# A change to a kernel

A Trainium2 kernel in raw Bass. Each change is traced through the code before it is run; then its result is given, and at the end why.

## The inputs

From the reference program:

~~~python
D_MODEL = 1024
BATCH = 1
SEQ = 512
DEPTH = 2
GRID_W = 64
CTX_LEN = 256
N_MIXERS = 4
EPS = 1e-6
ROPE_BASE = 10000.0
FOURIER_GROUPS = 8
DIFF_HEADS = 8
DIFF_HEAD_DIM = 64
DIFF_Q_BLOCK = 128
SSD_D_INNER = 2 * D_MODEL
SSD_HEAD_DIM = 64
SSD_HEADS = SSD_D_INNER // SSD_HEAD_DIM
SSD_STATE = 128
SSD_GROUPS = 8
SSD_CONV = 5
SSD_CONV_DIM = SSD_D_INNER + 2 * SSD_GROUPS * SSD_STATE
SSD_IN_DIM = SSD_D_INNER + SSD_CONV_DIM + 2 * SSD_HEADS
HGRN_HEAD_DIM = 128
HGRN_HEADS = D_MODEL // HGRN_HEAD_DIM
SCAN_CHUNK = 64
PEER_HEADS = 8
PEER_N_KEYS = 128
PEER_EXPERTS = PEER_N_KEYS ** 2
PEER_KEY_DIM = 256
PEER_TOPK = 16
PEER_BLOCK = 128
kernel_name = "hybrid_prefix_dit_fnet_diffattn_ssd_hgrn2_peer"
_drawn_inputs = setup_inputs
def setup_inputs(seed: int = 0) -> dict:
    key = jax.random.key(seed)
    ks = iter(jax.random.split(key, 40))
    D = D_MODEL
    def nrm(shape, scale):
        return jax.random.normal(next(ks), shape, jnp.float32) * scale
    def n_of(kind):
        return len(range(kind, DEPTH, N_MIXERS))
    nA, nB, nC, nD = n_of(0), n_of(1), n_of(2), n_of(3)
    dt0 = jnp.exp(jax.random.uniform(next(ks), (nC, 2, SSD_HEADS), jnp.float32,
                                     math.log(1e-3), math.log(1e-1)))
    return {
        "x": nrm((BATCH, SEQ, D), 1.0),
        "c": nrm((BATCH, D), 1.0),
        "ctx": nrm((BATCH, CTX_LEN, D), 1.0),
        "c_ctx": nrm((D,), 1.0),
        "w_mod": nrm((DEPTH, D, 6 * D), 0.5 * D ** -0.5),
        "b_mod": nrm((DEPTH, 6 * D), 0.02),
        "norm_g": 1.0 + nrm((DEPTH, 2, D), 0.02),
        "four_w_out": nrm((nA, D, D), D ** -0.5),
        "diff_w_in": nrm((nB, D, 3 * D), D ** -0.5),
        "diff_lam": nrm((nB, 4, DIFF_HEAD_DIM), 0.1),
        "diff_norm_g": 1.0 + nrm((nB, 2 * DIFF_HEAD_DIM), 0.02),
        "diff_w_out": nrm((nB, D, D), D ** -0.5),
        "ssd_w_in": nrm((nC, D, SSD_IN_DIM), D ** -0.5),
        "ssd_conv_w": nrm((nC, SSD_CONV, SSD_CONV_DIM), SSD_CONV ** -0.5),
        "ssd_conv_b": nrm((nC, SSD_CONV_DIM), 0.02),
        "ssd_a_log": jnp.log(jax.random.uniform(next(ks), (nC, 2, SSD_HEADS), jnp.float32, 1.0, 16.0)),
        "ssd_dt_bias": dt0 + jnp.log(-jnp.expm1(-dt0)),
        "ssd_d": 1.0 + nrm((nC, SSD_HEADS), 0.1),
        "ssd_norm_g": 1.0 + nrm((nC, SSD_D_INNER), 0.02),
        "ssd_w_out": nrm((nC, SSD_D_INNER, D), SSD_D_INNER ** -0.5),
        "hgrn_w_in": nrm((nD, D, 5 * D), D ** -0.5),
        "hgrn_lb": nrm((DEPTH, D), 0.1),
        "hgrn_norm_g": 1.0 + nrm((nD, D), 0.02),
        "hgrn_w_out": nrm((nD, D, D), D ** -0.5),
        "peer_wq": nrm((DEPTH, D, PEER_HEADS * PEER_KEY_DIM), D ** -0.5),
        "peer_keys": nrm((DEPTH, PEER_HEADS, 2, PEER_N_KEYS, PEER_KEY_DIM // 2), (PEER_KEY_DIM // 2) ** -0.5),
        "peer_u": nrm((DEPTH, PEER_EXPERTS, D), D ** -0.5),
        "peer_v": nrm((DEPTH, PEER_EXPERTS, D), 0.25),
        "final_g": 1.0 + nrm((D,), 0.02),
    }
def setup_inputs(seed=0):
    import zlib
    import numpy as np
    out = dict(_drawn_inputs(seed))
    spreads = {}
    factors = {'norm_g': 5.468, 'diff_lam': 2.69, 'diff_norm_g': 24.586, 'final_g': 7.412}
    for name, (base, spread) in spreads.items():
        noise = np.random.default_rng([zlib.crc32(name.encode()), seed]).standard_normal(out[name].shape)
        drawn = base * np.exp(spread * noise) if base else spread * noise
        out[name] = __import__('jax').numpy.asarray(drawn.astype(out[name].dtype))
    for name, factor in factors.items():
        out[name] = (out[name] * factor).astype(out[name].dtype)
    return out
~~~

## The kernel

This version passes the check below. Parts that the changes do not touch are left out, as marked.

~~~python
import math
import concourse.bass as bass
from concourse import mybir
P = 128
D = 1024
KD = D // P
SEQ, CTX = 512, 256
LT, CT = SEQ // P, CTX // P
NT = LT + CT
GRID_W = 64
GROUPS = 8
HEADS, HEAD_DIM = 8, 64
ROPE_BASE = 10000.0
PEER_HEADS = 8
N_KEYS = 128
EXPERTS = N_KEYS * N_KEYS
TOPK = 16
EPS = 1e-6
LAM_INIT = 0.8 - 0.6 * 0.7408182206817179
SLOTS = 8
BATCH = 2
BATCHES = TOPK // BATCH
AHEAD_UNITS = 20
# ... lines 24 to 26 left out
EARLY = 4
LATE = 12 - EARLY
IN_STEPS = 5
LATE_SUMS = [1] * 11 + [0, 6, 4, 1, 1, 1]
X_AT = 0
MOD2_AT = 6144
H_AT = 18432
# ... lines 34 to 54 stand in the diff
LATE_ONES1_AT = 16384
# ... lines 56 to 82 left out
PHT_AT = 14336
# ... lines 84 to 91 left out
KEYS_AT = 18152
# ... lines 93 to 96 left out
LAST_G_AT = 9216
# ... lines 98 to 104 stand in the diff
    PS = nc.alloc_psum_tensor("ps", [P, 8 * 512], F32)
    def at(off, *shape):
        n = 1
        for s in shape:
            n *= s
        v = A[:, off:off + n]
        if len(shape) == 2:
            v = v.rearrange("p (a b) -> p a b", b=shape[1])
        if len(shape) == 3:
            v = v.rearrange("p (a b c) -> p a b c", b=shape[1], c=shape[2])
        return v
    def bank(b, n=512):
        return PS[:, b * 512:b * 512 + n]
    X = at(X_AT, NT, D)
# ... lines 119 to 133 left out
    def sem(name):
        if name not in sems:
            sems[name] = nc.alloc_semaphore(name)
        return sems[name]
    def wait(eng, name, value):
        if not (isinstance(value, int) and value <= 0):
            eng.wait_ge(sem(name), value)
# ... lines 141 to 144 left out
    def late_place(i, ch, s):
        kind, half = ch // 2, ch % 2
# ... lines 147 to 149 left out
    def late_bank(i, j, s):
        if i == 0:
            return bank(4 + s)
# ... lines 153 to 162 stand in the diff
        return at((F_LATE_ACC_AT + 1024 * (j % 2) if i == 0 else LATE_A1_AT + 512 * (j % 2)) + 512 * s, 512)
# ... lines 164 to 167 left out
    def late_tables(eng, i):
        n = f"m{i}_late_"
        eng.dma_start(late_gain(i), norm_g[i:i + 1, 1, :].to_broadcast([P, D])).then_inc(sem(n + "bias"), 16)
        for kind in range(2, 6):
            for s in range(late_streams(i)):
                place = (at((F_GA1_AT if i == 0 else A_GA1_AT) + s * D, D) if kind == 2
                         else mod_row(MOD2_AT, kind % 3, s))
                eng.dma_start(place, b_mod[i:i + 1, kind * D:(kind + 1) * D].to_broadcast([P, D])
                              ).then_inc(sem(n + "bias"), 16)
    def late_load(eng, i, first=0, end=2 * LATE):
# ... lines 178 to 184 stand in the diff
        n = f"m{i}_late_"
        j, k0 = q // 2, q % 2 * (KD // 2)
        w = late_weights(i, q)
        dve.wait_ge(*late_landed(i, q))
        if q % 2 == 0:
            wait(dve, n + "spread", j - 1)
        for k in range(KD // 2):
            for s in range(late_streams(i)):
                a, c = late_acc(i, j, s), silu_c[:, k0 + k, s:s + 1]
                if k0 + k == 0:
                    last = nc.vector.tensor_scalar(a, w[:, k, :], c, None, ALU.mult)
                else:
                    last = nc.vector.scalar_tensor_tensor(out=a, in0=w[:, k, :], scalar=c, in1=a,
                                                          op0=ALU.mult, op1=ALU.add)
            if k < KD // 2 - 1:
                dve.drain()
        last.then_inc(sem(n + "used"), 1)
        last = dve.drain()
        if q % 2:
            last.then_inc(sem(n + "sum"), 1)
# ... lines 205 to 224 left out
        last = dve.drain()
        if k == KD - 1:
            last.then_inc(sem("m1_late_sum"), 1)
    def late_spread(pe, i, j):
        n = f"m{i}_late_"
        pe.wait_ge(sem(n + "sum"), j + 1)
        wait(pe, n + "read", j)
        for s in range(late_streams(i)):
            last = nc.tensor.matmul(late_bank(i, j, s), late_ones(i), late_acc(i, j, s), start=True, stop=True)
        last.then_inc(sem(n + "spread"), 1)
    def late_out(dve, i, j):
        n = f"m{i}_late_"
        ch = EARLY + j
        if j == 0:
            dve.wait_ge(sem(n + "bias"), 16 * (1 + 4 * late_streams(i)))
        dve.wait_ge(sem(n + "spread"), j + 1)
        for s in range(late_streams(i)):
            last = nc.vector.tensor_tensor(late_place(i, ch, s), late_place(i, ch, s), late_bank(i, j, s), ALU.add)
        last.then_inc(sem(n + "read"), 1)
        if ch // 2 == 4:
            dve.drain()
            for s in range(late_streams(i)):
                nc.vector.scalar_tensor_tensor(out=late_place(i, ch, s), in0=late_place(i, ch, s), scalar=1.0,
                                               in1=late_gain(i)[:, ch % 2 * 512:(ch % 2 + 1) * 512],
                                               op0=ALU.add, op1=ALU.mult)
    ORDER = list(range(NT))
    f_cols = at(F_COLS_AT, 3 * GROUPS)
    f_scale = at(F_COLS_AT + 24, GROUPS, 2)
# ... lines 253 to 265 stand in the diff
    def f_row(ch):
        return at(F_ROW_AT + 512 * ch, 512)[0:2, :]
# ... lines 268 to 278 stand in the diff
            sp.dma_start(at(F_WMOD_AT + 4096 * ch, 4096), w_mod0[ch]).then_inc(sem(f"mod_w{ch}"), 16)
# ... lines 280 to 283 left out
        sp.dma_start(f_ident, ident).then_inc(sem("e0_tables"), 16)
        sp.dma_start(at(SMALL_AT + 340, TOPK), iota).then_inc(sem("e0_tables"), 16)
        sp.dma_start(f_cols, cols[0]).then_inc(sem("f_cols_in"), 16)
        weights_in(1)
# ... lines 288 to 304 stand in the diff
        act.wait_ge(sem("eps"), 1)
        for lo, hi in ((0, LT), (LT, NT)):
            for t in range(lo, hi):
# ... lines 308 to 310 left out
            nc.scalar.activation(rstd[:, lo:hi], ssq[:, lo:hi], ACT.Sqrt, scale=1.0 / D, bias=eps
                                 ).then_inc(sem("f_rms"), 1)
# ... lines 313 to 342 stand in the diff
        nc.vector.memset(pick, 0.0)
# ... lines 344 to 346 left out
        for lo, hi in ((0, LT), (LT, NT)):
            for t in range(lo, hi, 2):
                dve.wait_ge(sem(f"x_in{t // 2}"), 16)
            dve.wait_ge(sem("f_rms"), 1 if lo == 0 else 2)
            nc.vector.reciprocal(rstd[:, lo:hi], rstd[:, lo:hi])
            dve.drain()
            half = (hi - lo) // 2
# ... lines 354 to 369 left out
            last.then_inc(sem("f_norm"), 1)
# ... lines 371 to 380 left out
        last.then_inc(sem("m0_part"), 1)
# ... lines 382 to 389 left out
        nc.vector.scalar_tensor_tensor(out=f_scale, in0=f_scale, scalar=1.0,
                                       in1=f_cols[:, 2 * GROUPS:3 * GROUPS].unsqueeze(2).to_broadcast([P, GROUPS, 2]),
                                       op0=ALU.add, op1=ALU.mult)
# ... lines 393 to 417 stand in the diff
            pe.wait_ge(sem(f"mod_w{ch}"), 16)
            wait(pe, "m0_row", ch - 1)
            end = KD // 2 if ch == EARLY - 1 else KD
# ... lines 421 to 424 left out
        def columns(ch):
            pe.wait_ge(sem("m0_row"), ch + 1)
            for b in range(4):
# ... lines 428 to 430 left out
                if ch == EARLY - 1:
                    if b == 0:
                        pe.wait_ge(sem("m0_part"), 1)
                    for s in range(2):
                        last = nc.tensor.matmul(f_cols_ps[:, o:o + 2], f_part(s)[:, b * P:(b + 1) * P],
                                                pick[:, 2 * s:2 * s + 2], start=False, stop=(s == 1))
# ... lines 437 to 461 stand in the diff
        product(1)
# ... lines 463 to 467 left out
        columns(2)
        columns(3)
        pe.wait_ge(sem("dft_in"), 48)
        pe.wait_ge(sem("f_norm"), 1)
        token_transform(0)
# ... lines 473 to 492 stand in the diff
    QT = at(A_QT_AT, LT, HEADS, P)
    a_cols = at(A_COLS_AT, 3 * KD)
# ... lines 495 to 516 left out
        return at(A_HT_AT[t] if t in FIRST else A_XN2_AT if t == FIFTH else A_HT2_AT, KD, P)
    def steps_through(c):
        return sum(1 for a, _ in STEPS[:N_FIRST] if a <= c)
    def turned(i):
        return sum(1 for c, _ in STEPS[:i] if c < 8)
# ... lines 522 to 582 left out
    def token_out(act, i, t, ps):
        act.wait_ge(sem("a_tr"), i + 1)
        s = t // LT
        for k in range(KD):
            last = nc.scalar.activation(a_tokens(t)[:, k, :], ps[:, k * P:(k + 1) * P], ACT.Identity,
                                        scale=a_scale[:, k, s:s + 1], bias=a_shift[:, k, s:s + 1])
# ... lines 589 to 640 left out
        cos = rope_sb[:, t, 0:1, :].to_broadcast([P, 4, 64])
# ... lines 642 to 646 left out
        sin = rope_sb[:, t, 1, :].rearrange("p (a b f) -> p a b f", a=2, b=2)
# ... lines 648 to 660 left out
        return sum(len(places(v)[0]) for v in range(SIDE + 3, u)) + n
# ... lines 662 to 724 left out
    scale = float(HEAD_DIM) ** -0.5
# ... lines 726 to 899 left out
    def attention_act(act, first_tile, second_copy):
# ... lines 901 to 907 left out
        def exponentials(i):
            act.wait_ge(sem("t_max"), i + 1)
            wait(act, "t_diff", i - 1)
            for c in range(2):
                last = nc.scalar.activation(prob(i)[:, c, :], score_ps(i)[:, c * K:(c + 1) * K], ACT.Exp,
                                            scale=scale,
                                            bias=neg_max[:, 2 * (i % 2) + c:2 * (i % 2) + c + 1],
# ... lines 915 to 1015 left out
    def square_roots(dve, first, end):
        mine = slice(HEADS * first, HEADS * end)
# ... lines 1018 to 1020 left out
        dve.wait_ge(sem("t_sum"), end)
        dve.drain()
        nc.vector.scalar_tensor_tensor(out=roots[:, mine], in0=sums, scalar=1.0 / P,
                                       in1=root_eps[:, mine], op0=ALU.mult, op1=ALU.add).then_inc(sem("t_root"), 1)
    def attention_finish(dve, m):
# ... lines 1026 to 1030 left out
        nc.vector.tensor_tensor(X[:, m, :], X[:, m, :], tmp, ALU.add).then_inc(sem("t_done"), 1)
# ... lines 1032 to 1039 stand in the diff
        past = layer * NT * PEER_HEADS * TOPK // SLOTS
        hT = at(PHT_AT, KD, P)
# ... lines 1042 to 1049 left out
        keys = at(KEYS_AT, 2 * PEER_HEADS * N_KEYS)
# ... lines 1051 to 1057 stand in the diff
        top = small[:, 0:32]
        top_i = small[:, 32:64].bitcast(U32)
        best = small[:, 64:80]
# ... lines 1061 to 1063 left out
        part = small[:, 176:208]
        shifted = small[:, 208:224]
        expo = small[:, 224:240]
        total = small[:, 240:241]
        rtotal = small[:, 241:242]
        dots = small[:, 308:324]
# ... lines 1070 to 1072 left out
        s1 = small[:, 357:358]
        q_ps, qT_ps = bank(2, 256), bank(2)[:, 256:512]
        def alone(r):
# ... lines 1076 to 1133 left out
        def key_product(pe, r):
# ... lines 1135 to 1139 left out
            table = at(A_KEYS0_AT + 256 * r, 256) if alone(r) else keys[:, head * 256:(head + 1) * 256]
# ... lines 1141 to 1190 left out
            nc.vector.tensor_scalar(shifted, best, best[:, 0:1], None, ALU.subtract).then_inc(S("best"), 1)
# ... lines 1192 to 1202 left out
        def expert_numbers(dve, r):
# ... lines 1204 to 1215 left out
            nc.vector.scalar_tensor_tensor(out=idx_sb[:, r % AHEAD_UNITS, :], in0=part[:, 0:16], scalar=float(N_KEYS),
                                           in1=part[:, 16:32], op0=ALU.mult, op1=ALU.add).then_inc(S("idx"), 1)
        def gates(dve, r):
# ... lines 1219 to 1221 left out
            nc.vector.tensor_scalar(gate_sb[:, r % AHEAD_UNITS, :], expo, rtotal, None, ALU.mult).then_inc(S("gates"), 1)
            dve.drain()
# ... lines 1224 to 1234 stand in the diff
            nc.scalar.activation(r1, s1, ACT.Sqrt, scale=1.0 / D, bias=eps).then_inc(S("rms"), 1)
        def norm_dve(dve, t):
# ... lines 1237 to 1242 left out
            nc.vector.tensor_tensor(h_of(t), h_of(t), mod_of(t, 0), ALU.add).then_inc(S("h"), 1)
# ... lines 1244 to 1400 left out
        def act_unit(act, u):
# ... lines 1402 to 1405 left out
            for b in range(BATCHES):
                for j in range(b * BATCH, (b + 1) * BATCH):
# ... lines 1408 to 1413 left out
                    weight = nc.scalar.activation(act_out[:, j:j + 1], act_out[:, j:j + 1], ACT.Copy,
                                                  scale=gate_sb[:, u % AHEAD_UNITS, j:j + 1])
# ... lines 1416 to 1522 left out
        def load_wq(eng, h):
            eng.dma_start(at(WQ_PLACES[layer][h], 2048), peer_wq[layer, h]).then_inc(sem(f"wq{h}"), 16)
        def gathers(pool):
            for n in range(slots):
# ... lines 1527 to 1531 left out
                if layer and n == 4 * TOPK:
                    pool.wait_ge(sem("t_done"), LT)
                    load_wq(pool, 0)
                if layer and n == 3:
                    pool.wait_ge(sem("t_sum"), LT)
                if layer and n == 4:
                    W(pool, "q", 2)
# ... lines 1539 to 1546 stand in the diff
                    in_offset=bass.IndirectOffsetOnAxis(ap=idx_sb[:, u % AHEAD_UNITS, j:j + 1], axis=0)
                ).then_inc(sem(f"landed{slot_of(n)}"), 16)
        def first_layer():
            with nc.Block() as block:
                @block.sync
# ... lines 1552 to 1560 stand in the diff
                    sp.wait_ge(sem("m0_late_spread"), LATE)
# ... lines 1562 to 1564 left out
                    for e in range(4):
                        slot_free(sp, slots - SLOTS + SLOT_ORDER.index(e))
                        ring_weights_in(sp, e)
# ... lines 1568 to 1577 stand in the diff
                        late_load(pool, 1, q, q + 1)
                @block.tensor
# ... lines 1580 to 1618 stand in the diff
                        act_unit(act, u)
                @block.vector
                def _(dve):
# ... lines 1622 to 1636 stand in the diff
                        dve_unit(dve, u)
                    finish_tile(dve, tiles - 1)
        def second_layer():
            with nc.Block() as block:
                @block.sync
                def _(sp):
                    attention_sp(sp)
                    sp.dma_start(at(A_KEYS0_AT, 512), keys_t[1][:, 0:512]).then_inc(S("keys"), 16)
                    sp.wait_ge(sem("t_mix"), len(UNITS))
                    sp.dma_start(keys, keys_t[1]).then_inc(S("keys"), 16)
                    for h in range(2, 6):
                        load_wq(sp, h)
                    sp.wait_ge(sem("t_done"), LT)
# ... lines 1650 to 1657 left out
                def _(pool):
# ... lines 1659 to 1669 left out
                def _(pe):
# ... lines 1671 to 1681 left out
                def _(act):
# ... lines 1683 to 1688 left out
                def _(dve):
# ... lines 1690 to 1700 left out
def kernel(**inputs):
# ... lines 1702 to 1708 left out
    def residue(n, r):
        step = n // P
# ... lines 1711 to 1725 stand in the diff
    row = (pos // GRID_W).astype(np.float32)[:, None] * freqs
# ... lines 1727 to 1742 stand in the diff
        "keys_t": g["peer_keys"].transpose(0, 4, 1, 2, 3).reshape(2, P, -1),
# ... lines 1744 to 1750 stand in the diff
    nc = bacc.Bacc("TRN2", target_bir_lowering=False, num_devices=1, dynamic_dma_scratch_size=4096)
    t = {k: nc.dram_tensor(k, v.shape, mybir.dt.from_np(v.dtype), kind="ExternalInput").ap() for k, v in arrays.items()}
# ... lines 1753 to 1758 stand in the diff
~~~

## The check

Each version is built for the chip and then run in the instruction-level simulator with its race detector on. The run must end, and the outputs must be finite and agree with the reference within bounds. A version can fail by a data race, a semaphore race, a deadlock, NaN or inf, wrong values, a read of memory that it has not written, or a refusal by the build. The simulator fills memory that was never written with NaN and refuses most reads of bytes that still belong to an earlier tile.

## Change 1, to the kernel above

~~~diff
--- before.py
+++ after.py
@@ -34,21 +34,31 @@
 F_GAIN_AT = 12288
 F_ROW_AT = 13312
 F_AB_AT = 13312
-F_RES_AT = 13312
+F_EXTRA_AT = 13312
 F_JUNK_AT = 15360
 F_COLS_AT = 17024
 F_Z_AT = 20200
 F_Z2_AT = 26344
+F_MINUS_AT = (26344, 26856)
 F_DFT_L_AT = 27368
-F_DFT_C_AT = 28904
-F_DFT_G_AT = 29416
-F_LATE_W_AT = 29672
+F_DFT_C_AT = 28136
+F_DFT_G_AT = 28392
+F_PLUS_AT = (28800, 54224)
+F_SP64_AT = 29312
+F_LATE_W_AT = (29672, 31720, 18152)
 F_ONES_AT = 33768
+F_C64_AT = 33896
+F_SPEC_AT = 34280
 F_GA1_AT = 34536
 F_WMOD_AT = 36584
-F_YT_AT = 36584
-F_WOUT_AT = 42728
+F_LOW_AT = (50920, 42728)
+F_HIGH_AT = (44776, 38632)
+F_SUM_AT = (36584, 40680)
+F_YC_AT = 46824
+F_YS_AT = 48360
+F_W64_AT = 49896
 F_LATE_ACC_AT = 53200
+F_EVEN_AT = (55248, 55760)
 LATE_W1_AT = (44776, 46824, 12288, 14336)
 LATE_A1_AT = 7168
 LATE_G1_AT = 9216
@@ -98,7 +108,7 @@
 PERS_AT = 52968
 ARENA = 56272
 def build(nc, x, cc, w_mod0, w_early1, w_late1, b_mod, norm_g, cols, four_w, diff_w_in, diff_lam, diff_g, diff_w_out, peer_wq,
-          keys_t, experts, final_g, dft_l, dft_c, dft_g, rope, sel, ident, iota, out):
+          keys_t, experts, final_g, dft_l, dft_c, dft_g, rope, four_w64, ident, iota, out):
     F32, U32 = mybir.dt.float32, mybir.dt.uint32
     ALU, ACT, AX = mybir.AluOpType, mybir.ActivationFunctionType, mybir.AxisListType
     A = nc.alloc_sbuf_tensor("arena", [P, ARENA], F32)
@@ -153,10 +163,19 @@
         return bank(j % 2 if j < IN_STEPS - 1 else 7 if j < IN_STEPS else 4 if j == IN_STEPS else 1 if j < LATE - 1 else 5)
     def late_weights(i, q):
         if i == 0:
-            return at(F_LATE_W_AT + 2048 * (q % 2), KD // 2, 512)
+            return at(F_LATE_W_AT[late_buffer(q)], KD // 2, 512)
         return at(LATE_W1_AT[q % 4 if q < 2 * (IN_STEPS + 1) else q % 2], KD // 2, 512)
+    def late_buffer(q):
+        return q % 3 if q < 2 * (LATE - 2) else q % 2
     def late_landed(i, q):
-        return sem(f"m{i}_late_w{q % (4 if i else 2)}"), 16 * (q // (4 if i else 2) + 1)
+        if i == 0:
+            return (sem(f"m0_late_w{late_buffer(q)}"),
+                    16 * sum(1 for v in range(q + 1) if late_buffer(v) == late_buffer(q)))
+        return sem(f"m{i}_late_w{q % 4}"), 16 * (q // 4 + 1)
+    def late_buffer_free(i, q):
+        if i == 0:
+            return max([v + 1 for v in range(q) if late_buffer(v) == late_buffer(q)], default=0)
+        return q - 1 if q >= 2 * (IN_STEPS + 2) else q - 3
     def late_acc(i, j, s):
         if i == 0 and j == LATE - 1:
             return at(HNEXT_AT + 512 * s, 512)
@@ -178,7 +197,7 @@
         n = f"m{i}_late_"
         for q in range(first, end):
             chunk = (w_mod0 if i == 0 else w_late1)[(EARLY if i == 0 else 0) + q // 2]
-            wait(eng, n + "used", q - 1 if i == 0 or q >= 2 * (IN_STEPS + 2) else q - 3)
+            wait(eng, n + "used", late_buffer_free(i, q))
             eng.dma_start(late_weights(i, q).rearrange("p k n -> p (k n)"),
                           chunk[:, q % 2 * 2048:q % 2 * 2048 + 2048]).then_inc(late_landed(i, q)[0], 16)
     def late_sum(dve, i, q):
@@ -253,13 +272,17 @@
     f_shift = at(F_COLS_AT + 40, GROUPS, 2)
     f_ident = at(PIDENT_AT, P)
     f_z = [at(F_Z_AT + D * k, D) for k in range(6)] + [at(F_Z2_AT, D)]
-    f_dftL = at(F_DFT_L_AT, 6, 256)
-    f_dftC = at(F_DFT_C_AT, 2, 256)
-    f_dftG = at(F_DFT_G_AT, 2, P)
-    f_wout = at(F_WOUT_AT, 2, KD, 512)
-    YT = at(F_YT_AT, NT, GROUPS, P)
-    f_res = at(F_RES_AT, 512)
-    OUT_HALF = [(0, 0), (0, 1)] + [(t, half) for half in range(2) for t in range(1, NT)]
+    f_dftL = at(F_DFT_L_AT, 768)
+    f_dftC = at(F_DFT_C_AT, 2, P)
+    f_dftG = at(F_DFT_G_AT, 399)
+    PAIRS = ((0, 3), (1, 2), (4, 5))
+    ITEMS = [(0, 0), (0, 1), (1, 0), (2, 0), (1, 1), (2, 1)]
+    SPECIAL = {0: 0, 2: 32}
+    YC, YS = at(F_YC_AT, 4, 3 * P), at(F_YS_AT, 4, 3 * P)
+    f_c64, f_sp64 = at(F_C64_AT, 3 * P)[0:GROUPS, :], at(F_SP64_AT, 64)[0:GROUPS, :]
+    f_spec = at(F_SPEC_AT, 4, 64)
+    f_w64 = at(F_W64_AT, D)[0:GROUPS, :]
+    f_extra = at(F_EXTRA_AT, D)[0:64, :]
     f_cols_ps = bank(3, 32)
     def f_weights(ch):
         return at(F_WMOD_AT + 4096 * ch, KD, 512)
@@ -268,11 +291,31 @@
     def f_part(s):
         return at(F_JUNK_AT + 512 * s, 512)
     def f_ab(g):
-        return at(F_AB_AT + 1536 * (g % 2), 2, SEQ + CTX)
-    def f_out_ps(i):
-        return bank((0, 1, 6, 7)[i % 4])
+        return at(F_AB_AT + 768 * (g % 2), 6, P)
+    def f_con(g):
+        return bank(2)[:, 256 * (g % 2):256 * (g % 2) + 256]
+    def f_low(half):
+        return at(F_LOW_AT[half], 2048)
+    def f_high(half):
+        return at(F_HIGH_AT[half], 2048)
+    def f_sum(half):
+        return at(F_SUM_AT[half], 2048)
+    def f_even_ps(i):
+        return bank((0, 6)[i % 2])
+    def f_odd_ps(i):
+        return bank((1, 7)[i % 2])
+    def f_even(i):
+        return at(F_EVEN_AT[i % 2], 512)
+    def f_plus(i):
+        return at(F_PLUS_AT[i % 2 if i >= 2 else 0], 512)
+    def f_minus(i):
+        return at(F_MINUS_AT[i % 2], 512)
+    def f_half(i):
+        return slice(512 * ITEMS[i][1], 512 * ITEMS[i][1] + 512)
+    def f_gain(i):
+        return at(F_GA1_AT + PAIRS[ITEMS[i][0]][0] // LT * D, D)[:, f_half(i)]
+    xt = x.rearrange("(t p) d -> p t d", p=P)
     def fourier_sp(sp):
-        xt = x.rearrange("(t p) d -> p t d", p=P)
         def tiles_in(pair):
             sp.dma_start(X[:, 2 * pair:2 * pair + 2, :], xt[:, 2 * pair:2 * pair + 2, :]).then_inc(sem(f"x_in{pair}"), 16)
         def weights_in(ch):
@@ -288,17 +331,46 @@
         tiles_in(2)
         weights_in(2)
         weights_in(3)
-        sp.dma_start(at(F_DFT_L_AT, 1536), dft_l).then_inc(sem("dft_in"), 16)
-        sp.dma_start(at(F_DFT_C_AT, 512), dft_c).then_inc(sem("dft_in"), 16)
-        sp.dma_start(at(F_DFT_G_AT, 256), dft_g).then_inc(sem("dft_in"), 16)
-        late_load(sp, 0, 0, 2 * LATE)
+        sp.dma_start(at(F_DFT_L_AT, 768), dft_l).then_inc(sem("dft_in"), 16)
+        sp.dma_start(at(F_DFT_C_AT, 256), dft_c).then_inc(sem("dft_in"), 16)
+        sp.dma_start(at(F_DFT_G_AT, 399), dft_g).then_inc(sem("dft_in"), 16)
+        late_load(sp, 0, 0, 2 * (LATE - 2))
     def fourier_pool(pool):
         pool.wait_ge(sem("m0_product"), EARLY - 1)
         late_tables(pool, 0)
         pool.wait_ge(sem("m0_product"), EARLY)
+        pool.wait_ge(sem("m0_part"), 1)
         for half in range(2):
-            pool.dma_start(at(F_WOUT_AT + 4096 * half, 4096), four_w[:, half * 4096:half * 4096 + 4096]
-                           ).then_inc(sem(f"wout_in{half}"), 16)
+            for part, place in enumerate((f_low(half), f_high(half))):
+                o = 4096 * half + 2048 * part
+                pool.dma_start(place, four_w[:, o:o + 2048]).then_inc(sem(f"wout_in{half}"), 16)
+        pool.dma_start(f_w64, four_w64).then_inc(sem("wout_in1"), 16)
+        pool.wait_ge(sem("f_norm"), 2)
+        for pair in range(3):
+            pool.dma_start(X[:, 2 * pair:2 * pair + 2, :], xt[:, NT + 2 * pair:NT + 2 * pair + 2, :]
+                           ).then_inc(sem("x_again"), 16)
+        for half in range(2):
+            pool.wait_ge(sem(f"wout_in{half}"), 32 + 16 * half)
+            nc.gpsimd.tensor_tensor(f_sum(half), f_low(half), f_high(half), ALU.add)
+            pool.drain()
+            nc.gpsimd.tensor_tensor(f_high(half), f_low(half), f_high(half), ALU.subtract).then_inc(sem("f_fold"), 1)
+    def fourier_no_sine(pool):
+        pool.wait_ge(sem("f_chan_out"), 4)
+        nc.gpsimd.memset(YS[:, :, 0:1], 0.0)
+        nc.gpsimd.memset(YS[:, :, 256 + SPECIAL[2]:256 + SPECIAL[2] + 1], 0.0).then_inc(sem("f_fold"), 1)
+    def fourier_rest(pool, i):
+        pair, half = ITEMS[i]
+        pool.wait_ge(sem("f_parted"), i + 1)
+        if i == 0:
+            pool.wait_ge(sem("x_again"), 48)
+        both = ([f_plus(i)] if i >= 2 else []) + [f_minus(i)]
+        tiles = PAIRS[pair][2 - len(both):]
+        for a in both:
+            nc.gpsimd.tensor_tensor(a, a, f_gain(i), ALU.mult)
+        pool.drain()
+        for t, a in zip(tiles, both):
+            last = nc.gpsimd.tensor_tensor(X[:, t, f_half(i)], X[:, t, f_half(i)], a, ALU.add)
+        last.then_inc(sem("f_done"), 1)
     def fourier_act(act):
         act.wait_ge(sem("c_in"), 16)
         nc.scalar.activation(silu_c.rearrange("p k s -> p (k s)"), c_in, ACT.Silu).then_inc(sem("silu"), 1)
@@ -313,30 +385,44 @@
         for ch in range(EARLY):
             act.wait_ge(sem("m0_product"), ch + 1)
             nc.scalar.copy(f_row(ch), bank(6 + ch % 2)[0:2, :]).then_inc(sem("m0_row"), 1)
-        def chan_out(g):
-            act.wait_ge(sem("f_chan"), g + 1)
-            nc.scalar.copy(YT[:, 0:LT, g, :], bank(3).rearrange("p (t n) -> p t n", n=P))
-            nc.scalar.copy(YT[:, LT:, g, :], bank(6, 256).rearrange("p (t n) -> p t n", n=P)).then_inc(sem("f_chan_out"), 1)
+        def chan_out(q):
+            act.wait_ge(sem("f_chan"), 2 * q + 2)
+            nc.scalar.copy(YC[:, q, :], bank(3, 3 * P))
+            nc.scalar.copy(f_spec[:, q, :].rearrange("p (s n) -> p s n", n=32),
+                           bank(3)[:, 3 * P:3 * P + 2].unsqueeze(2).to_broadcast([P, 2, 32]))
+            last = nc.scalar.copy(YS[:, q, :], bank(6, 3 * P))
+            if q == 3:
+                nc.scalar.copy(f_c64, bank(7)[0:GROUPS, 0:3 * P])
+                last = nc.scalar.copy(f_sp64.rearrange("p (s n) -> p s n", n=32),
+                                      bank(7)[0:GROUPS, 3 * P:3 * P + 2].unsqueeze(2).to_broadcast([GROUPS, 2, 32]))
+            last.then_inc(sem("f_chan_out"), 1)
         act.wait_ge(sem("f_coef"), 1)
         for g in range(GROUPS):
             act.wait_ge(sem("f_token"), g + 1)
             wait(act, "f_chan", g - 1)
             ab = f_ab(g)
-            lat = PS[:, 0:2 * 512].rearrange("p (r c k) -> p c k r", r=4, c=2)
-            con = bank(2).rearrange("p (r c k) -> p c k r", r=2, c=2)
-            for c in range(2):
-                nc.scalar.activation(ab[:, c, 0:SEQ].rearrange("p (k r) -> p k r", r=4), lat[:, c, :, :], ACT.Copy,
-                                     scale=f_scale[:, g, 0:1])
-                nc.scalar.activation(ab[:, c, SEQ:].rearrange("p (k r) -> p k r", r=2), con[:, c, :, :], ACT.Copy,
-                                     scale=f_scale[:, g, 1:2])
+            first = SPECIAL[2]
+            nc.scalar.activation(ab[:, 0:4, :], bank(g % 2).rearrange("p (b n) -> p b n", n=P), ACT.Copy,
+                                 scale=f_scale[:, g, 0:1])
+            nc.scalar.activation(ab[:, 4:6, :], f_con(g).rearrange("p (b n) -> p b n", n=P), ACT.Copy,
+                                 scale=f_scale[:, g, 1:2])
             act.drain()
-            nc.scalar.activation(ab[:, 0, 0:1], PS[:, 0:1], ACT.Identity, scale=f_scale[:, g, 0:1],
+            nc.scalar.activation(ab[:, 0, 0:1], bank(g % 2, 1), ACT.Identity, scale=f_scale[:, g, 0:1],
                                  bias=f_shift[:, g, 0:1])
-            nc.scalar.activation(ab[:, 0, SEQ:SEQ + 1], bank(2, 1), ACT.Identity, scale=f_scale[:, g, 1:2],
-                                 bias=f_shift[:, g, 1:2]).then_inc(sem("f_parts"), 1)
-            if g >= 1:
-                chan_out(g - 1)
-        chan_out(GROUPS - 1)
+            nc.scalar.activation(ab[:, 4, first:first + 1], f_con(g)[:, first:first + 1], ACT.Identity,
+                                 scale=f_scale[:, g, 1:2], bias=f_shift[:, g, 1:2]).then_inc(sem("f_parts"), 1)
+            if g % 2 == 0 and g:
+                chan_out(g // 2 - 1)
+        chan_out(3)
+    def even_out(act, i):
+        act.wait_ge(sem("f_out"), i + 1)
+        wait(act, "f_out_read", i - 1)
+        nc.scalar.copy(f_even(i), f_even_ps(i)).then_inc(sem("f_even"), 1)
+    def special_out(act):
+        act.wait_ge(sem("f_special"), 1)
+        for half in range(2):
+            last = nc.scalar.copy(f_extra[:, 512 * half:512 * half + 512], bank(2 + half)[0:64, :])
+        last.then_inc(sem("f_extra"), 1)
     def fourier_dve(dve):
         nc.vector.memset(eps, EPS).then_inc(sem("eps"), 1)
         nc.vector.memset(late_ones(0), 1.0)
@@ -393,25 +479,44 @@
         for s, n in enumerate((SEQ, CTX)):
             nc.vector.tensor_scalar(f_shift[:, :, s], f_shift[:, :, s], float(math.sqrt(n / P)), None, ALU.mult)
         dve.drain().then_inc(sem("f_coef"), 1)
-        for j in range(LATE - 2):
+        for j in range(LATE - 3):
             late_sum(dve, 0, 2 * j)
+            late_sum(dve, 0, 2 * j + 1)
             if j >= 1:
                 late_out(dve, 0, j - 1)
-            late_sum(dve, 0, 2 * j + 1)
-            if j >= LATE - 5:
-                dve.drain()
-                for i in range(2):
-                    fourier_finish(dve, 2 * (j - (LATE - 5)) + i)
+        dve.drain()
+        for i in range(2):
+            fourier_parts(dve, i)
+            fourier_first(dve, i)
+        late_sum(dve, 0, 2 * (LATE - 3))
+        late_out(dve, 0, LATE - 4)
+        late_sum(dve, 0, 2 * (LATE - 3) + 1)
+        dve.wait_ge(sem("f_extra"), 1)
+        for i in range(2):
+            fourier_special(dve, i).then_inc(sem("f_parted"), 1)
         late_out(dve, 0, LATE - 3)
         dve.drain()
-    def fourier_finish(dve, i):
-        t, half = OUT_HALF[i]
-        mine = slice(512 * half, 512 * (half + 1))
-        dve.wait_ge(sem("f_out"), i + 1)
-        nc.vector.tensor_tensor(f_res, f_out_ps(i), at(F_GA1_AT + t // LT * D, D)[:, mine], ALU.mult
-                                ).then_inc(sem("f_out_read"), 1)
+    def fourier_parts(dve, i):
+        dve.wait_ge(sem("f_even"), i + 1)
+        wait(dve, "f_done", i - 1 if i >= 2 else 0)
+        nc.vector.tensor_tensor(f_plus(i), f_even(i), f_odd_ps(i), ALU.add)
+        last = nc.vector.tensor_tensor(f_minus(i), f_even(i), f_odd_ps(i), ALU.subtract)
+        last.then_inc(sem("f_out_read"), 1)
+        last = dve.drain()
+        if i >= 2:
+            if ITEMS[i][0] in SPECIAL:
+                fourier_special(dve, i)
+                last = dve.drain()
+            last.then_inc(sem("f_parted"), 1)
+    def fourier_special(dve, i):
+        p = SPECIAL[ITEMS[i][0]]
+        return nc.vector.tensor_copy(f_minus(i)[p:p + 1, :], f_extra[p:p + 1, f_half(i)])
+    def fourier_first(dve, i):
+        if i == 0:
+            dve.wait_ge(sem("x_again"), 48)
+        nc.vector.tensor_tensor(f_plus(i), f_plus(i), f_gain(i), ALU.mult)
         dve.drain()
-        nc.vector.tensor_tensor(X[:, t, mine], X[:, t, mine], f_res, ALU.add).then_inc(sem("f_done"), 1)
+        nc.vector.tensor_tensor(X[:, 0, f_half(i)], X[:, 0, f_half(i)], f_plus(i), ALU.add).then_inc(sem("f_first"), 1)
         dve.drain()
     def fourier_pe(pe):
         def product(ch):
@@ -437,25 +542,37 @@
             if ch == EARLY - 1:
                 last.then_inc(sem("m0_cols"), 1)
         def token_transform(g):
-            wait(pe, "f_parts", g)
-            for o, z, tab, first, end in ((0, 0, 0, True, True), (2, 6, 1, True, True),
-                                          (1, 2, 2, True, False), (3, 2, 3, True, False),
-                                          (1, 3, 4, False, True), (3, 3, 5, False, True)):
-                nc.tensor.matmul(PS[:, o * 256:(o + 1) * 256], f_z[z][:, g * P:(g + 1) * P], f_dftL[:, tab, :],
+            wait(pe, "f_parts", g - 1)
+            for o, n, z, tab, first, end in ((0, P, 0, 0, True, True), (P, P, 6, P, True, True),
+                                             (2 * P, 2 * P, 2, 2 * P, True, False), (2 * P, 2 * P, 3, 4 * P, False, True)):
+                nc.tensor.matmul(bank(g % 2)[:, o:o + n], f_z[z][:, g * P:(g + 1) * P], f_dftL[:, tab:tab + n],
                                  start=first, stop=end)
             if g == 0:
                 pe.wait_ge(sem("f_norm"), 2)
             for r in range(2):
-                last = nc.tensor.matmul(bank(2)[:, r * 256:(r + 1) * 256], f_z[LT + r][:, g * P:(g + 1) * P],
+                last = nc.tensor.matmul(f_con(g)[:, r * P:(r + 1) * P], f_z[LT + r][:, g * P:(g + 1) * P],
                                         f_dftC[:, r, :], start=True, stop=True)
             last.then_inc(sem("f_token"), 1)
         def channel_transform(g):
             pe.wait_ge(sem("f_parts"), g + 1)
-            wait(pe, "f_chan_out", g)
-            for o, lo, hi in ((bank(3), 0, SEQ), (bank(6, 256), SEQ, SEQ + CTX)):
-                for tab in range(2):
-                    last = nc.tensor.matmul(o, f_dftG[:, tab, :], f_ab(g)[:, tab, lo:hi],
-                                            start=(tab == 0), stop=(tab == 1))
+            if g % 2 == 0:
+                wait(pe, "f_chan_out", g // 2)
+            odd, ab = g % 2, f_ab(g)
+            cos, sine, alone = ab[:, :, 0:64], ab[:, :, 64:P], (ab[:, 0, 64:65], ab[:, 4, 64 + SPECIAL[2]:65 + SPECIAL[2]])
+            o = P * (1 - odd) // 2
+            table = f_dftG[:, o:o + P]
+            nc.tensor.matmul(bank(3, 3 * P).rearrange("p (b n) -> p b n", n=64), table, cos, start=not odd, stop=odd == 1)
+            for s in range(2):
+                nc.tensor.matmul(bank(3)[:, 3 * P + s:3 * P + s + 1], table, alone[s], start=False, stop=odd == 1,
+                                 skip_group_check=True)
+            nc.tensor.matmul(bank(6, 3 * P).rearrange("p (b n) -> p b n", n=64), f_dftG[:, 192 + o:192 + o + P], sine,
+                             start=not odd, stop=odd == 1)
+            ends = f_dftG[:, 384 + 7 - g:384 + 15 - g]
+            nc.tensor.matmul(bank(7)[0:GROUPS, 0:3 * P].rearrange("p (b n) -> p b n", n=64), ends, cos,
+                             start=g == 0, stop=g == GROUPS - 1)
+            for s in range(2):
+                last = nc.tensor.matmul(bank(7)[0:GROUPS, 3 * P + s:3 * P + s + 1], ends, alone[s],
+                                        start=False, stop=g == GROUPS - 1, skip_group_check=True)
             last.then_inc(sem("f_chan"), 1)
         pe.wait_ge(sem("silu"), 1)
         product(0)
@@ -473,20 +590,31 @@
         for g in range(1, GROUPS):
             token_transform(g)
             channel_transform(g - 1)
-            if g in (3, 5, 7):
-                late_spread(pe, 0, (g - 3) // 2)
+            if g in (4, 7):
+                late_spread(pe, 0, (g - 4) // 3)
         channel_transform(GROUPS - 1)
     def fourier_out(pe, i):
-        t, half = OUT_HALF[i]
+        pair, half = ITEMS[i]
+        mine = slice(pair * P, (pair + 1) * P)
         if i == 0:
-            pe.wait_ge(sem("f_chan_out"), GROUPS)
-        if i < 2:
-            pe.wait_ge(sem(f"wout_in{half}"), 16)
-        wait(pe, "f_out_read", i - 3)
-        for k in range(KD):
-            last = nc.tensor.matmul(f_out_ps(i), YT[:, t, k, :], f_wout[:, half, k, :],
-                                    start=(k == 0), stop=(k == KD - 1))
+            pe.wait_ge(sem("f_chan_out"), 4)
+            pe.wait_ge(sem("wout_in1"), 48)
+            pe.wait_ge(sem("f_fold"), 3)
+        wait(pe, "f_out_read", i - 1)
+        even_product(pe, f_even_ps(i), YC[:, :, mine], f_c64[:, mine], half)
+        odd = f_high(half).rearrange("p (q n) -> p q n", n=512)
+        for q in range(4):
+            last = nc.tensor.matmul(f_odd_ps(i), YS[:, q, mine], odd[:, q, :], start=(q == 0), stop=(q == 3))
         last.then_inc(sem("f_out"), 1)
+    def even_product(pe, out_ps, rows, ends, half):
+        even = f_sum(half).rearrange("p (q n) -> p q n", n=512)
+        for q in range(4):
+            nc.tensor.matmul(out_ps, rows[:, q, :], even[:, q, :], start=(q == 0), stop=False)
+        return nc.tensor.matmul(out_ps, ends, f_w64[:, half * 512:half * 512 + 512], start=False, stop=True)
+    def fourier_specials(pe):
+        for half in range(2):
+            last = even_product(pe, bank(2 + half)[0:64, :], f_spec, f_sp64, half)
+        last.then_inc(sem("f_special"), 1)
     KT = at(A_KT_AT, NT, HEADS, P)
     def v_of(t):
         return at(A_V_AT + D * t, D)
@@ -1032,8 +1160,15 @@
         dve.drain()
     def peer(layer, order):
         n_ = f"e{layer}_"
-        S = lambda name: sem(n_ + name)
-        W = lambda eng, name, value: wait(eng, n_ + name, value)
+        BOTH = {"dots": NT * PEER_HEADS * TOPK, "idx": NT * PEER_HEADS, "gates": NT * PEER_HEADS,
+                "expo": NT * PEER_HEADS, "best": NT * PEER_HEADS, "rms": NT, "h": NT, "hT": NT}
+        def S(name):
+            return sem("e_" + name if name in BOTH else n_ + name)
+        def W(eng, name, value):
+            if name in BOTH and value > 0:
+                wait(eng, "e_" + name, layer * BOTH[name] + value)
+            elif name not in BOTH:
+                wait(eng, n_ + name, value)
         tiles = len(order)
         units = tiles * PEER_HEADS
         slots = units * TOPK
@@ -1051,7 +1186,7 @@
         wq = [at(place, KD, 256) for place in WQ_PLACES[layer]]
         ring = at(RING_AT, SLOTS, 2 * D)
         SLOT_ORDER = list(range(SLOTS)) if layer else [7, 3, 4, 0, 1, 2, 5, 6]
-        F_OUT_READY = (0, 7, 7, 8, 10, 12)
+        F_OUT_READY = (0, 0, 4, 4, 6)
         def slot_of(n):
             return SLOT_ORDER[n % SLOTS]
         small = at(SMALL_AT, 360)
@@ -1224,11 +1359,12 @@
         def norm_act(act, t):
             W(act, "x_out", (0, 0, 1, 2, 2, 3)[t] if layer == 0 else t - 1)
             if t == 0:
-                act.wait_ge(sem("t_done" if layer else "f_done"), 1 if layer else 2)
+                act.wait_ge(sem("t_done" if layer else "f_first"), 1 if layer else 2)
             if t == 1 and layer:
                 act.wait_ge(sem("t_done"), LT)
             if t == 1 and layer == 0:
                 act.wait_ge(sem("m0_late_spread"), LATE)
+                act.wait_ge(sem("f_done"), len(ITEMS))
             junk = at(PHT_AT if t == 0 else HNEXT_AT, D) if t == 0 or layer == 0 and t == 3 else h_of(t)
             nc.scalar.activation(junk, X[:, order[t], :], ACT.Square, accum_out=s1)
             act.drain()
@@ -1539,8 +1675,15 @@
                 if layer and n == SLOTS - 1:
                     W(pool, "scores", 2)
                     pool.wait_ge(sem("t_lam_sum"), 3)
-                if layer == 0 and 1 <= n < len(F_OUT_READY):
-                    pool.wait_ge(sem("f_out"), F_OUT_READY[n])
+                if layer == 0 and n == 0:
+                    pool.wait_ge(sem("f_fold"), 2)
+                if layer == 0 and n < len(F_OUT_READY):
+                    wait(pool, "f_out", F_OUT_READY[n])
+                if layer == 0 and n == 4:
+                    fourier_rest(pool, 3)
+                if layer == 0 and n == SLOTS:
+                    fourier_rest(pool, 4)
+                    fourier_rest(pool, 5)
                 slot_free(pool, n - SLOTS)
                 nc.gpsimd.indirect_dma_start(
                     out=ring[:, slot_of(n), :], out_offset=None, in_=experts,
@@ -1552,9 +1695,10 @@
                 def _(sp):
                     fourier_sp(sp)
                     sp.wait_ge(sem("f_token"), GROUPS)
-                    for h in range(2, 4):
-                        load_wq(sp, h)
-                    sp.wait_ge(sem("f_done"), 2 * NT)
+                    load_wq(sp, 2)
+                    late_load(sp, 0, 2 * (LATE - 2), 2 * LATE)
+                    sp.wait_ge(sem("f_done"), len(ITEMS))
+                    load_wq(sp, 3)
                     load_wq(sp, 7)
                     sp.wait_ge(sem("m0_late_used"), 2 * LATE - 1)
                     load_wq(sp, 4)
@@ -1568,10 +1712,14 @@
                 @block.gpsimd
                 def _(pool):
                     fourier_pool(pool)
-                    pool.dma_start(keys, keys_t[0]).then_inc(S("keys"), 16)
                     pool.wait_ge(sem("f_token"), GROUPS)
                     for h in range(2):
                         load_wq(pool, h)
+                    fourier_no_sine(pool)
+                    pool.wait_ge(sem("m0_late_used"), 2 * (LATE - 2))
+                    pool.dma_start(keys, keys_t[0]).then_inc(S("keys"), 16)
+                    for i in range(3):
+                        fourier_rest(pool, i)
                     gathers(pool)
                     for q in range(2):
                         slot_free(pool, slots - SLOTS + SLOT_ORDER.index(4 + q))
@@ -1580,39 +1728,43 @@
                 def _(pe):
                     fourier_pe(pe)
                     fourier_out(pe, 0)
+                    late_spread(pe, 0, 2)
                     fourier_out(pe, 1)
                     late_spread(pe, 0, 3)
+                    fourier_specials(pe)
+                    late_spread(pe, 0, 4)
                     fourier_out(pe, 2)
+                    late_spread(pe, 0, 5)
                     fourier_out(pe, 3)
-                    late_spread(pe, 0, 4)
-                    fourier_out(pe, 4)
-                    fourier_out(pe, 5)
-                    late_spread(pe, 0, 5)
-                    fourier_out(pe, 6)
                     turn_h(pe, 0)
                     q_product(pe, 0)
                     q_turn(pe, 0)
                     W(pe, "keys", 16)
                     key_product(pe, 0)
-                    for i in range(7, 10):
-                        fourier_out(pe, i)
+                    fourier_out(pe, 4)
+                    fourier_out(pe, 5)
                     late_spread(pe, 0, 6)
-                    fourier_out(pe, 10)
-                    fourier_out(pe, 11)
                     q_product(pe, 1)
                     q_turn(pe, 1)
                     key_product(pe, 1)
-                    pe.wait_ge(sem("f_out_read"), 2 * NT)
+                    pe.wait_ge(sem("f_out_read"), len(ITEMS))
                     for u in range(units):
                         pe_unit(pe, u)
                 @block.scalar
                 def _(act):
                     fourier_act(act)
+                    even_out(act, 0)
+                    even_out(act, 1)
+                    special_out(act)
                     norm_act(act, 0)
+                    even_out(act, 2)
+                    even_out(act, 3)
                     copy_h(act, 0)
                     copy_q(act, 0)
                     copy_qT(act, 0)
                     gate_exp(act, 0)
+                    even_out(act, 4)
+                    even_out(act, 5)
                     copy_q(act, 1)
                     copy_qT(act, 1)
                     for u in range(units):
@@ -1622,15 +1774,13 @@
                     fourier_dve(dve)
                     norm_dve(dve, 0)
                     late_sum(dve, 0, 12)
-                    fourier_finish(dve, 6)
+                    fourier_parts(dve, 2)
+                    fourier_parts(dve, 3)
                     route_first(dve, 0)
-                    fourier_finish(dve, 7)
                     late_sum(dve, 0, 13)
-                    fourier_finish(dve, 8)
-                    fourier_finish(dve, 9)
+                    fourier_parts(dve, 4)
+                    fourier_parts(dve, 5)
                     late_out(dve, 0, 6)
-                    fourier_finish(dve, 10)
-                    fourier_finish(dve, 11)
                     first_keys(dve, 1)
                     last_keys(dve, 1)
                     for u in range(units):
@@ -1711,15 +1861,33 @@
         a = 2.0 * np.pi * ((np.arange(P)[:, None] * (step * np.arange(P)[None, :] + r)) % n) / n
         norm = 1.0 / np.sqrt(n * (D // GROUPS))
         return np.cos(a) * norm, np.sin(a) * norm
-    (c0, s0), (c1, s1), (c2, s2), (c3, s3) = [residue(SEQ, r) for r in range(4)]
-    dft_l = np.concatenate([c0, s0, c2, s2, -c1, -s1, -c3, -s3, s1, -c1, -s3, c3], 1).astype(np.float32)
+    h = P // 2
+    (c0, s0), (c1, s1), (c2, s2), (_, _) = [residue(SEQ, r) for r in range(4)]
+    zero, two = np.concatenate([c0[:, h:h + 1], s0[:, 1:h]], 1), lambda c, s: [c[:, 0:h], s[:, 0:h], c[:, h:], s[:, h:]]
+    dft_l = np.concatenate([c0[:, 0:h], zero, c2[:, 0:h], s2[:, 0:h]] + two(-c1, -s1) + two(s1, -c1), 1).astype(np.float32)
     (c0, s0), (c1, s1) = [residue(CTX, r) for r in range(2)]
-    dft_c = np.concatenate([c0, s0, -c1, -s1], 1).astype(np.float32)
+    even = np.arange(h)
+    even[[0, 32]] = even[[32, 0]]
+    zero = s0[:, even]
+    zero[:, 32] = c0[:, h]
+    dft_c = np.concatenate([c0[:, even], zero, -c1[:, 0:h], -s1[:, 0:h]], 1).astype(np.float32)
+    j = np.arange(h)
+    front = np.concatenate([4 * j, 4 * j + 2])
+    back = SEQ - front
+    back[0] = SEQ // 2
+    ones = 4 * np.arange(P) + 1
+    con = np.concatenate([2 * even, 2 * j + 1])
+    con_back = CTX - con
+    con_back[32] = CTX // 2
+    order = np.concatenate([front, ones, SEQ - ones, back])
+    con_order = np.concatenate([con, con_back])
     cols = np.stack([np.concatenate([a.reshape(GROUPS, P).T for a in
                                      (g["b_mod"][i, 0:D], g["b_mod"][i, D:2 * D], g["norm_g"][i, 0])], 1)
                      for i in range(2)])
     cg, sg = dft(P, P, 1.0)
-    dft_g = np.concatenate([cg, -sg], 1).astype(np.float32)
+    none = np.zeros((P, h))
+    dft_g = np.concatenate([none, cg[:, 0:h], none, none, -sg[:, 0:h], none, none[:, 0:7], cg[:, h:h + 1], none[:, 0:7]],
+                           1).astype(np.float32)
     nf = HEAD_DIM // 4
     freqs = np.float32(ROPE_BASE) ** (-np.arange(nf, dtype=np.float32) / np.float32(nf))
     pos = np.arange(SEQ)
@@ -1727,16 +1895,20 @@
     col = (pos % GRID_W).astype(np.float32)[:, None] * freqs
     cos = np.concatenate([np.cos(row)] * 2 + [np.cos(col)] * 2, 1)
     sin = np.concatenate([-np.sin(row), np.sin(row), -np.sin(col), np.sin(col)], 1)
-    rope = np.stack([cos, sin], 1).reshape(LT, P, 128).transpose(1, 0, 2).reshape(P, -1).astype(np.float32)
-    sel = np.zeros((2, 2, P), np.float32)
-    sel[0, 0] = sel[1, 1] = 1.0
+    rope = np.stack([cos, sin], 1)[order].reshape(LT, P, 128).transpose(1, 0, 2).reshape(P, -1).astype(np.float32)
+    four = g["four_w_out"][0].reshape(4, 2, P, 2, 512)
+    low, high = four[:, :, 0:h], np.zeros((4, 2, h, 2, 512), np.float32)
+    high[:, :, 1:] = four[:, :, :h:-1]
+    low, high = [a.transpose(3, 1, 2, 0, 4).reshape(2, P, 4 * 512) for a in (low, high)]
+    four_w = np.concatenate([low[0], high[0], low[1], high[1]], 1)
     def lines(w, cols):
         return w.reshape(KD, P, -1, cols).transpose(2, 1, 0, 3).reshape(-1, P, KD * cols)
     arrays = {
-        "x": np.concatenate([g["x"][0], g["ctx"][0]], 0),
+        "x": np.concatenate([g["x"][0], g["ctx"][0], g["x"][0][order], g["ctx"][0][con_order]], 0),
         "cc": np.stack([g["c"][0], g["c_ctx"]], 1).reshape(KD, P, 2).transpose(1, 0, 2).reshape(P, 2 * KD),
         "w_mod0": lines(g["w_mod"][0], 512), "w_early1": lines(g["w_mod"][1, :, 0:2 * D], 256),
-        "w_late1": lines(g["w_mod"][1, :, 2 * D:6 * D], 512), "b_mod": g["b_mod"], "norm_g": g["norm_g"], "four_w": np.concatenate(list(lines(g["four_w_out"][0], 512)), 1),
+        "w_late1": lines(g["w_mod"][1, :, 2 * D:6 * D], 512), "b_mod": g["b_mod"], "norm_g": g["norm_g"], "four_w": four_w,
+        "four_w64": g["four_w_out"][0].reshape(GROUPS, P, D)[:, h],
         "diff_w_in": lines(g["diff_w_in"][0], 256), "diff_lam": g["diff_lam"].reshape(1, -1), "diff_g": g["diff_norm_g"],
         "diff_w_out": lines(g["diff_w_out"][0], D)[0],
         "peer_wq": np.stack([lines(w, 256) for w in g["peer_wq"]], 0),
@@ -1744,7 +1916,7 @@
         "experts": np.concatenate([g["peer_u"], g["peer_v"]], 2).reshape(2 * EXPERTS, 2 * D),
         "final_g": g["final_g"][None, :],
         "cols": cols, "dft_l": dft_l, "dft_c": dft_c, "dft_g": dft_g, "rope": rope,
-        "sel": sel.reshape(2, 2 * P), "ident": np.eye(P, dtype=np.float32),
+        "ident": np.eye(P, dtype=np.float32),
         "iota": np.tile(np.arange(TOPK, dtype=np.float32), (P, 1)),
     }
     arrays = {k: np.ascontiguousarray(v) for k, v in arrays.items()}
@@ -1753,6 +1925,7 @@
     out = nc.dram_tensor("out", (SEQ, D), mybir.dt.float32, kind="ExternalOutput").ap()
     build(nc, t["x"], t["cc"], t["w_mod0"], t["w_early1"], t["w_late1"], t["b_mod"], t["norm_g"], t["cols"], t["four_w"], t["diff_w_in"], t["diff_lam"],
           t["diff_g"], t["diff_w_out"], t["peer_wq"], t["keys_t"], t["experts"], t["final_g"], t["dft_l"], t["dft_c"],
-          t["dft_g"], t["rope"], t["sel"], t["ident"], t["iota"], out)
+          t["dft_g"], t["rope"], t["four_w64"], t["ident"], t["iota"], out)
     r = run_bass_kernel_spmd(nc, [arrays], core_ids=[0])
-    return r.results[0]["out"].reshape(1, SEQ, D)
+    place = np.argsort(order)
+    return r.results[0]["out"][place].reshape(1, SEQ, D)
~~~

### Trace

1. Hunks in order.
- Offsets: new `F_EXTRA`, `F_MINUS`, `F_PLUS`, `F_SP64`, `F_C64`, `F_SPEC`, `F_LOW`/`F_HIGH`/`F_SUM`, `F_YC`/`F_YS`, `F_W64` and `F_EVEN`; a third `F_LATE_W` buffer.
- Late weights: `late_buffer`, `late_landed`, `late_buffer_free`.
- Views: half tables, 3 pairs x 2 halves in `ITEMS`, `f_con(g)` as halves of bank 2, even/odd banks 0,6 and 1,7.
- SP and Pool: weights as low/high, folds, `x_again`, `fourier_rest`.
- ACT: new `chan_out`, part copies, `even_out`, `special_out`.
- DVE: `fourier_parts`, `fourier_special`, `fourier_first`.
- PE: `token_transform` waits `f_parts` at g - 1; channel transforms on banks 3, 6, 7; split output product.
- Peer: shared `e_` semaphores, `F_OUT_READY`, waits in `norm_act`.
- Engine programs reordered. Host tables, row order and final `argsort` changed.

2. Space. DFT_L 27368+768=28136, DFT_C +256=28392, DFT_G +399=28791, below F_PLUS 28800. 28800+512=29312, SP64 ends at 29376, below 29672. ONES 33768+128=33896, C64 +384=34280, SPEC +256=34536, which is GA1. YC 46824+1536=48360, YS +1536=49896, W64 +1024=50920. EVEN[1] 55760+512=56272, exactly ARENA. Nothing runs over.

3. Late weights. Loads q=0..11 use buffers 0,1,2 in turn. q=12 uses buffer 0 and waits used >= 10 (last user q=9). q=13 waits 11, q=14 waits 13, q=15 waits 14. `late_landed` at q=3 is 32 on `m0_late_w0`, at q=12 it is 80. Buffer 2 (18152..20200) is also the keys area. The keys DMA now follows `pool.wait_ge(sem("m0_late_used"), 2 * (LATE - 2))`, that is 12, and q=11 is the last user of buffer 2. That closes it on the late side. Any earlier users of 18152 would be in left-out lines.

4. Does folding overwrite modulation weights? F_LOW[0] at 50920 lies in w_mod chunk 3, whose second half DVE sums. Pool waits `m0_product` 4 and `m0_part` 1 first. `wout_in0` reaches 32 and `wout_in1` 48 with `f_w64`; the fold waits 32 + 16*half. Sum, drain, then the in-place difference: ordered.

5. Gathers. Ring slots appear to be 36584 + 2048*e: 7=low0, 3=low1, 4=high0, 0=sum0, 1=high1, 2=sum1, 5=YC/YS, 6=YS/W64 (`RING_AT` is left out). n=0 and n=1 need `f_fold` 2. n=2 and n=3 wait `f_out` 4, and items 0..3 hold every half 0 item; specials come before item 2. n=4 waits 6, so all readers are done. This mapping is consistent.

6. Do the waits cycle? DVE parts(2) waits `f_done` 1, parts(3) 2, parts(4) 3, parts(5) 4. Pool runs rest(0..2) before the gathers, rest(3) at n=4 after `f_out` 6, and rest(4), rest(5) at n=8. PE item 5 waits `f_out_read` 4, supplied by parts(3), which needs `f_done` 2. So `f_out` reaches 6 before rest(3) is required, then parts(5) proceeds. SP waits `f_done` 6 only after loading q=15, which needs used 14 from `late_sum(dve, 0, 13)`. No cycle there.

7. Late spreads. PE spreads 0 and 1 at g=4 and 7; spread(2) follows item 0, spread(3) item 1, spread(4) the specials, spread(5) item 2. DVE's late_out(3) is in its loop and spread(4) waits read 4, which that supplies. Item 2 waits `f_out_read` 1 from parts(0), and parts(0) waits only for ACT's `even_out(0)`. Spread(5) needs sum 6 and read 5, both before late_out(5). It terminates.

8. Buffer reuse. F_PLUS[1] at 54224 is the odd late accumulator. Its last user j=5 is read by spread(5); late_out(5) waits spread 6 before parts(3) writes. j=7 goes to HNEXT. f_plus(0) and f_plus(1) share 28800, with drains in `fourier_first`. f_minus(2) waits rest(0). `x_again` follows `f_norm` 2. `norm_act(0)` reads X tile 0 after `f_first` 2, both halves; tile 1 waits `f_done` 6. These close.

9. Values. DC sits at ab[0,0] and, for context, at block 4 column 32, since `even[[0, 32]]` swaps it. The Nyquist cosine sits in sine columns 64 and 96; `fourier_no_sine` zeroes YS at 0 and 256+32. Rows 0 and 32 of the mirrored tile come from `f_extra`. Output rows sum even and odd, mirrored rows subtract, matching `order`; `argsort` restores it. In bank 3, `alone` uses start=False after a start=True has cleared the bank's bits: it overwrites on even g and adds on odd g. Bank 7 starts at g=0 only. Consistent.

10. Shared semaphores. `BOTH` offsets by the layer 0 total, for example 768 for `dots`. The increment sites are partly left out, so the per-slot count of `dots` cannot be confirmed.

11. Token-phase PSUM. `wait(pe, "f_parts", g - 1)` lets token(g) run while ACT still handles g-1. Latent outputs alternate whole banks through `bank(g % 2)`. Context outputs do not: `return bank(2)[:, 256 * (g % 2):256 * (g % 2) + 256]`. Take g=2. PE has passed channel(0), which waited `f_parts` 1, and token(2) also needs 1. It writes bank 2 columns 0..255. ACT, released by `f_token` 2, reads `f_con(1)`, bank 2 columns 256..511, and raises `f_parts` to 2 only afterwards. Is there another ordering edge? ACT's chan_out(0) comes after that increment; PE's channel(1) comes after token(2). Nothing orders the ACT read against the PE write. g=7 repeats it: token(7) needs 6, the ACT read of f_con(6) yields 7.

12. Are disjoint halves enough? The Trainium skill's PSUM page states that a TensorE write and a ScalarE read in one bank and quadrant collide even at disjoint columns, and that guards must go by bank rather than address. Both accesses cover all 128 partitions. The removed wait was `f_parts` at g, which had ordered them.

13. Other banks. Specials use 2 and 3 after `f_chan_out` 4. ACT copies them before `norm_act`, on which `turn_h` depends. Even/odd products alternate 0/6 and 1/7 behind `f_out_read`. These close.

14. Weighing. Space, waits and table algebra hold in the printed lines. The open item is the bank 2 sharing, met from the first overlapped groups: a PSUM bank conflict with no ordering edge. The doubt is whether the check follows bytes, in which case the disjoint halves pass. The forecast is a bank conflict.

Verdict before the run: it fails with a data race (chance of passing: 45 in 100).

### Result

The version failed with a data race.

~~~text
PsumBankConflict: PSUM bank conflict (core 0): Activation READ(ps) and the earlier PE WRITE(ps) both use PSUM bank 2, partitions 0-31, and nothing orders them: the earlier instruction is PE instruction #64 and engine Activation is only synchronized with PE instructions through #58.
Prior Instruction I-3433 :  PE Matmult out=[dt.float32@ps_set+1408:[[4096, 128], [1, 128]]] in=[dt.float32@arena_set+28264:[[56272, 128], [1, 128]], dt.float32@arena_set+25448:[[56272, 128], [1, 128]]] start_tensor_calc=True stop_tensor_calc=True tile_size=(128, 128) tile_position=(0, 0)  update:S[f_token]++1
Current Instruction I-7603 : ACT Activation out=[dt.float32@arena_set+13824:[[56272, 128], [1, 256]]] in=[dt.float32@ps_set+1024:[[4096, 128], [1, 256]], 0, dt.float32@arena_set+17049:[[56272, 128], [1, 1]], 0] func=ActivationFunctionType.Copy 
~~~

## Trying a fix

Step 11 found this fault, one group earlier than its example: ACT reads `f_con(0)` (1024) against PE #64, the last `f_con(1)` matmul (1408), with Activation synchronized only through #58, the end of `token_transform(0)`. The context matmuls need `f_parts` at g; latent ones can keep g - 1.

~~~diff
--- before.py
+++ after.py
@@ -550,4 +550,5 @@
             if g == 0:
                 pe.wait_ge(sem("f_norm"), 2)
+            wait(pe, "f_parts", g)
             for r in range(2):
                 last = nc.tensor.matmul(f_con(g)[:, r * P:(r + 1) * P], f_z[LT + r][:, g * P:(g + 1) * P],
~~~

ACT raises `f_parts` to g after both reads of `f_con(g - 1)`, so bank 2 is ordered, while latent matmuls still overlap in `bank(g % 2)`. No cycle arises: ACT's part g - 1 needs `f_token` g and at most `f_chan` g - 2, and PE has issued both producers. The main risk is a second fault, hidden so far, in the output phase or in reuse of left-out regions and shared semaphores. Chance of passing: 66 in 100.

The patched version passed the check.

The run confirms the added wait: `f_parts` at g now precedes the context matmuls, so the bank 2 conflict is cured, and the feared second fault did not appear in the simulator; the patched version was not run on a chip. The context matmuls give up their overlap with ACT's handling of the group before, while the latent ones keep theirs. No other place to mend shows in the printed lines.

## Why change 1 failed

The Trainium skill's PSUM page gives the rule that decides the case: a TensorE write and a ScalarE read in one bank and quadrant collide even at disjoint columns. The halves in `f_con` separate bytes, not banks. Before the change, `wait(pe, "f_parts", g)` at the head of `token_transform` protected both kinds of output. By the same page a chip would be harmed when the accesses overlap: status 1004 and mostly wrong data for the reader.

The trace in hindsight. The forecast was right. Steps 11 and 12 decided it and hold: the lowered `f_parts` wait, the shared bank 2, and the rule that guards go by bank. Step 11 worked the pair token(2) against `f_con(1)`, which is unordered too; the message reports the pair one group earlier, where the wait value is 0 and `wait` emits nothing. The doubt in step 14, whether the check follows bytes, is settled: it reports disjoint columns of one bank. Step 5 guessed the ring places from a left-out `RING_AT`, and step 10 left the `dots` count open. The patched version keeps both pieces of code, so its pass speaks for them in the simulator.

To carry over. When a wait between two engines that use PSUM is lowered to let groups overlap, check that every buffer used early sits in another bank, or at least in another quadrant of 32 partitions, since other columns of the same bank and quadrant do not separate them. Start at the first trip, where the lowered value may be 0 and no wait is emitted.
